# A change to a kernel

A Trainium2 kernel in Tile. Each change is traced through the code before it is run; then its result is given, and at the end why.

## The inputs

From the reference program:

~~~python
D_MODEL = 1024
BATCH = 1
SEQ = 512
DEPTH = 1
GRID_W = 64
CTX_LEN = 256
N_FOURIER_GROUPS = 4
FOURIER_GROUP_W = 128
FOURIER_W = N_FOURIER_GROUPS * FOURIER_GROUP_W
N_HEADS = 8
QK_NOPE = 64
QK_ROPE = 32
HEAD_QK = QK_NOPE + QK_ROPE
V_DIM = 64
Q_LORA = 256
KV_LORA = 128
MLA_W = N_HEADS * V_DIM
N_BRANCH = 2
D_FF = 4 * D_MODEL
D_IN = FOURIER_W + Q_LORA + KV_LORA + QK_ROPE + N_BRANCH * D_MODEL
ROPE_THETA = 10000.0
Q_BLOCK = 128
EPS = 1e-6
D_MIX = D_MODEL
D_CONV = D_MIX // 2
D_MLSTM = D_MIX - D_CONV
N_HEADS_2 = 4
HEAD_DIM = D_MLSTM // N_HEADS_2
CONV_WIDTH = 31
QK_CONV_WIDTH = 4
CHUNK = 128
N_GROUPS = 4
EXPERTS_PER_GROUP = 8
N_EXPERTS = N_GROUPS * EXPERTS_PER_GROUP
TOP_K = 2
D_EXPERT = D_MODEL // 2
MOE_BLOCK = 256
F_BIAS_LO = 3.0
F_BIAS_HI = 6.0
D_IN_2 = 2 * D_CONV + 4 * D_MLSTM + 2 * N_HEADS_2
_drawn_inputs = setup_inputs
def setup_inputs(seed=0):
    out = dict(first_inputs(seed))
    for name, value in second_inputs(seed + 1).items():
        if name != "x":
            out[name + "_2"] = value
    return out
def setup_inputs(seed=0):
    import zlib
    import numpy as np
    out = dict(_drawn_inputs(seed))
    spreads = {}
    factors = {'ctx': 3.928,
     'norm1_g': 4.459,
     'b_gate': 8.0,
     'q_norm_g': 8.0,
     'kv_norm_g': 8.0,
     'q_gain': 8.0,
     'k_gain': 8.0,
     'conv_b_2': 3.221,
     'conv_ln_g_2': 4.904,
     'conv_ln_b_2': 4.77,
     'qk_conv_b_2': 5.825,
     'mlstm_norm_g_2': 3.062,
     'norm_ffn_g_2': 2.908,
     'router_group_b_2': 8.0,
     'router_expert_b_2': 5.622,
     'final_norm_g_2': 2.806}
    for name, (base, spread) in spreads.items():
        noise = np.random.default_rng([zlib.crc32(name.encode()), seed]).standard_normal(out[name].shape)
        drawn = base * np.exp(spread * noise) if base else spread * noise
        out[name] = __import__('jax').numpy.asarray(drawn.astype(out[name].dtype))
    for name, factor in factors.items():
        out[name] = (out[name] * factor).astype(out[name].dtype)
    return out
~~~

## The kernel

This version passes the check below. Parts that the changes do not touch are left out, as marked.

~~~python
import math
from contextlib import ExitStack, contextmanager
import numpy as np
import concourse.bass as bass
import concourse.tile as tile
from concourse import mybir
from concourse._compat import with_exitstack
F32 = mybir.dt.float32
F32R = mybir.dt.float32r
BF = mybir.dt.bfloat16
I32 = mybir.dt.int32
AF = mybir.ActivationFunctionType
OP = mybir.AluOpType
AX = mybir.AxisListType
PSUM = bass.MemoryType.PSUM
DRAM = bass.MemoryType.DRAM
D = 1024
S = 512
NCTX = 256
KC = D // 128
# ... lines 21 to 27 left out
def dense_units():
    u = []
    u += [("kvq", k) for k in range(4)]
# ... lines 31 to 53 left out
ON_POOL = [("kvq", k) for k in range(4)]
# ... lines 55 to 63 left out
def _rope():
    rows = S // 64
    row = np.repeat(np.arange(rows, dtype=np.float32), 64)
    col = np.tile(np.arange(64, dtype=np.float32), rows)
    fr = (np.float32(10000.0) ** (-np.arange(8, dtype=np.float32) / np.float32(8))).astype(np.float32)
    ar, ac = row[:, None] * fr[None], col[:, None] * fr[None]
# ... lines 70 to 81 left out
NVEC = _n
ROW = {}
_n = 0
for _name, _w in [("qr", 32), ("qrp", 32), ("kr", 32), ("krp", 32), ("rb", 36), ("bv", 512), ("ffn", 1024),
                  ("fin", 1024)]:
    ROW[_name] = (_n, _n + _w)
    _n += _w
NROW = _n
def lay_out(p):
# ... lines 91 to 99 left out
    kvq = kt(np.concatenate([w_in[:, 768:896], w_in[:, 896:928], w_in[:, 512:768]], axis=1))
# ... lines 101 to 103 left out
    wif = np.zeros((D, 128), f)
# ... lines 105 to 107 left out
    def unit(d):
        k = d[0]
        if k == "kvq":
            return kvq[:, 2 * d[1]:2 * d[1] + 2]
        if k == "kvb":
            return kvb
        if k == "qb":
            return qb[:, d[1]]
        if k == "f":
            return mt(w_in[:, :512], d[1])
        if k == "gf":
            return mt(w_in[:, 928:1952], d[1])
        if k == "ga":
            return mt(w_in[:, 1952:], d[1])
        if k == "dftg":
            n = np.arange(128)[:, None]
            half = (1 - 2 * (n % 2)) / math.sqrt(S)
            return np.concatenate([cg, sg, half.astype(f), 0 * cg[:, :1]], axis=1)
        if k == "dfts":
            s = [slice(i * 128, i * 128 + 128) for i in (2 * d[1], 2 * d[1] + 1)]
            return np.concatenate([t[i][:, :256] for i in s for t in (cs, ss)], axis=1)
        if k in ("wf", "wo"):
            w = a["w_fourier"][0] if k == "wf" else a["w_mla_o"][0]
            return np.stack([mt(w, 2 * d[1]), mt(w, 2 * d[1] + 1)], axis=1)
        if k == "out":
            return mt(a["w_out"][0], d[1])
        if k == "up":
            return mt(a["w_up"][0], d[1])
        if k == "down":
            return mt(a["w_down"][0][d[1] * 1024:(d[1] + 1) * 1024], d[2])
        if k == "if":
            return mt(wif, 0)
        if k == "in2":
            return mt(w_in2[:, in2[d[1]]:], d[2])
        if k == "v":
            return kt(w_in2[:, 2048:2560])[:, 2 * d[1]:2 * d[1] + 2]
        if k == "out2":
            w = a["w_out_2"][0][512 * d[1]:512 * d[1] + 512]
            return np.stack([mt(w, 2 * d[2]), mt(w, 2 * d[2] + 1)], axis=1)
        raise KeyError(d)
    us = dense_units()
    wd = np.zeros(((len(us) + 1) // 2, 128, 2, 1024), f)
    for i, d in enumerate(us):
        b = np.asarray(unit(d)).reshape(128, -1)
        wd[i // 2, :, i % 2, :b.shape[1]] = b
    vec = np.zeros((128, NVEC), f)
    def put(n, b):
        lo, hi = VEC[n]
        vec[:b.shape[0], lo:hi] = b.reshape(b.shape[0], -1)
# ... lines 157 to 179 left out
    row = np.concatenate([
# ... lines 181 to 188 left out
    cst = np.zeros((128, 5, 128), f)
    cst[:, 0] = np.eye(128)
    cst[:, 1] = i[:, None] <= i[None, :]
    cst[:, 2] = np.where(i[:, None] > i[None, :], 1e30, 0.0)
    cst[:, 3] = i[None, :]
    cst[:, 4, 0:32] = 32 - i[:32]
    cst[:, 4, 32:36] = 4 - i[:4]
    cst[:, 4, 36] = i
    for r in range(2):
        cst[r::32, 4, 37 + r] = 1.0
    cst[:, 4, 39:47] = 128 * (i[:8] - 16)
    cst[:, 4, 112] = i // 32
    cst[:, 4, 80:112] = i[:, None] % 32 == i[None, :32]
    cst[:, 4, 48:80] = 31 - i[:32] + 1e5 * np.maximum(FIX - i[:32], 0)
# ... lines 203 to 206 left out
    return {
        "xT": kt(a["x"][0].T), "ctxT": kt(a["ctx"][0].T),
        "cv": np.stack([cols(a["c"][0]), cols(a["c_ctx"])], axis=1),
        "ada0": a["ada_w"][0][:, :2048].reshape(8, 128, 2, 8, 128).transpose(3, 1, 0, 2, 4),
        "ada_w": a["ada_w"][0][:, 2048:], "wd": wd, "vec": vec, "row": row, "rope": rope, "cst": cst, "rw": rw, "cw": cw,
# ... lines 212 to 214 left out
def mixer_kernel(ctx: ExitStack, tc: tile.TileContext, io, out, stop=None, dbg=None):
# ... lines 216 to 219 left out
    def opened(name, **kw):
        g = tc.tile_pool(name=name, bufs=1, reuse_waits="tile", **kw)
# ... lines 222 to 224 left out
    def closed(*names):
        for n in names:
            guards.pop(n).__exit__(None, None, None)
# ... lines 228 to 233 left out
    h3d = dp.tile([S, D], F32, name="h3d")
    x3d = dp.tile([S, D], F32, name="x3d")
    y2 = nc.dram_tensor("y2", (2 * S, D), F32, kind="Internal").ap()
# ... lines 237 to 252 left out
    vec = cp.tile([128, NVEC], F32, name="vec")
    cst = cp.tile([128, 5, 128], F32, name="cst")
    cv = cp.tile([128, 2, 8], F32, name="cv")
    rowa = cp.tile([128, ROW["rb"][1]], F32, name="rowa")
    ident = cst[:, 0]
    ones = cp.tile([128, 128], F32, name="ones")
    cmat = cp.tile([128, KC, 32], F32, name="cmat")
    def V(n, j=0, p=128):
        lo, hi = VEC[n]
        return vec[:p, lo + j:lo + j + 1]
    def VV(n, a=0, b=None):
        lo, hi = VEC[n]
        return vec[:, lo + a:(hi if b is None else lo + b)]
    units = dense_units()
    def after(a, b):
        tc.add_manual_dep(a.ins, b.ins.name, mybir.DependencyInfo(mybir.DependencyClass.Sync, mybir.DependencyReason.DATA),
                          reason="order of transfers")
# ... lines 270 to 275 left out
    class Stream:
        WB = 3
        LA = 2
        def __init__(self):
# ... lines 280 to 283 left out
            self.free = []
# ... lines 285 to 289 left out
            self.ub = {}
# ... lines 291 to 293 left out
        def add(self, src, what=None):
            self.items.append(src)
            return len(self.items) - 1
        def slot(self, i):
            j = i - self.first
            if i < 10 and i not in self.ub.values():
# ... lines 300 to 302 left out
            self.place[j] = self.free.pop(0)
            return self.take(self.place[j])
        def take(self, p):
            return ws.tile([128, 2048], F32, tag="w", name="w", bufs=self.WB) if p == "w" else p
        def issue(self, upto, queue=nc.sync):
# ... lines 308 to 310 left out
            while self.issued[x] <= min(upto, (self.first, len(self.items))[x] - 1):
# ... lines 312 to 314 left out
                if type(src) is tuple:
                    n, e, h = src
                    src = {"g": egv, "u": euv, "d": edv}[n]
                    src = src[e] if e < FIX else src[bass.ds(self.nth(e), 1)].rearrange("o p n -> (o p) n")
# ... lines 319 to 323 left out
                if x:
                    n = 6 if i - self.first > 17 and len(self.items) - i > 24 else 3
                    if i - n in self.loads:
                        after(d, self.loads[i - n])
# ... lines 328 to 338 left out
        def width(self, d):
            return {"kvq": 832, "qb": 768, "dftg": 258}.get(d[0], 1024)
        def prep(self, u):
            while self.prepped <= min(u, len(units) - 1):
# ... lines 343 to 346 left out
                w = self.block(self.ub[k // 2])[:, (k % 2) * 1024:(k % 2) * 1024 + n]
# ... lines 348 to 350 left out
                eng = pool if units[k] in ON_POOL else dve
                eng.tensor_tensor(l[:, :n], w, h[:, :n].bitcast(F32), op=OP.subtract)
                self.hl[k] = (h, l)
                self.prepped += 1
        def unit(self, *d):
            assert units[self.ui] == d, (units[self.ui], d)
            self.prep(self.ui + self.LA)
            self.ui += 1
            return self.hl.pop(self.ui - 1)
        def held(self, h, l, *d):
            k = self.ui
            assert units[k] == d and self.prepped == k, (units[k], d)
            n = self.width(d)
            w = self.block(self.ub[k // 2])[:, (k % 2) * 1024:(k % 2) * 1024 + n]
            act.copy(h, w)
            dve.tensor_tensor(l, w, h.bitcast(F32), op=OP.subtract)
            self.prepped += 1
            self.ui += 1
    st = Stream()
    ada_ap = io["ada_w"].rearrange("(k p) n -> k p n", p=128)
    nw = io["wd"].shape[0]
    wd = io["wd"].rearrange("n p a b -> n p (a b)")
    ada0 = io["ada0"].rearrange("c p k s n -> c p (k s n)")
    ada_blk = {}
    for c in range(KC):
        ada_blk[0, c] = st.add(ada0[c])
        if c in (0, 4):
            st.ub[c // 4] = st.add(wd[c // 3])
    for i in range(2, nw):
        if i == 10:
            for part in (1, 2):
                for k in range(KC):
                    ada_blk[part, k] = st.add(ada_ap[k][:, 2048 * part - 2048:2048 * part])
        st.ub[i] = st.add(wd[i])
    st.first = len(st.items)
    st.issued[1] = st.first
    egv, euv, edv = io["eg"], io["eu"], io["ed"]
    eblk = {}
    M0, Q0 = FIX + 8, FIX + 16
    def rows(e):
        return 128 if e < M0 else 64 if e < Q0 else 32
    def few(e):
        return rows(e) == 64
    def quad(e):
        return rows(e) == 32
    LASTS = 4
    seq = [0, Q0, 1]
    for n in range(M0 - FIX):
        seq += [Q0 + 1 + n, FIX + n]
    n = M0 - FIX + 1 + Q0
    mids = list(range(M0, Q0))
    seq += mids[:3] + list(range(n, NE - LASTS)) + mids[3:] + list(range(NE - LASTS, NE))
    assert sorted(seq) == list(range(NE))
# ... lines 404 to 416 left out
        dve.tensor_tensor(o, a, h.bitcast(F32), op=OP.subtract)
    NEWT = 1597463007.0
    def rsqrt(pool_, v, n, p=128):
        s = pool_.tile([128, 3, n], F32, name="nwt", tag=f"nwt{n}", bufs=2)
        y, t, w = (s[:p, i] for i in range(3))
        c = 3.0 / 8
        dve.tensor_scalar(y.bitcast(I32), v.bitcast(I32), -0.5, NEWT, op0=OP.mult, op1=OP.add)
        dve.tensor_tensor(t, y, y, op=OP.mult)
        dve.tensor_tensor(t, t, v, op=OP.mult)
        dve.scalar_tensor_tensor(w, t, -10.0 / 3, t, op0=OP.add, op1=OP.mult)
        dve.scalar_tensor_tensor(y, w, 5.0, y, op0=OP.add, op1=OP.mult)
        dve.tensor_tensor(t, y, y, op=OP.mult)
        dve.scalar_tensor_tensor(w, t, -0.5 * c ** 3, v, op0=OP.mult, op1=OP.mult)
        dve.scalar_tensor_tensor(y, w, 1.5 * c, y, op0=OP.add, op1=OP.mult)
        return y
    def out_dbg(name, t):
        if name in dbg:
            pool.dma_start(dbg[name], t)
    HX = opened("hx", side="right")
    R1 = opened("r1", side="right")
    st.start = R1
    xc = R1.tile([128, KC, 768], F32, name="xc")
    nc.sync.dma_start(cv, io["cv"])
    for h in range(4):
        k = slice(2 * h, 2 * h + 2)
        nc.sync.dma_start(xc[:, k, 0:512], io["xT"][:, k])
    pool.dma_start(cst, io["cst"])
    pool.dma_start(vec, io["vec"])
    dve.memset(ones, 1.0)
    dve.memset(cmat, 0.0)
    act.activation(cmat[:, :, 0:2], cv.rearrange("p s k -> p k s"), AF.Silu)
    st.issue(1)
    for h in range(2):
        k = slice(4 * h, 4 * h + 4)
        nc.sync.dma_start(xc[:, k, 512:768], io["ctxT"][:, k])
    st.issue(9)
    pool.dma_start(rowa, bass.AP(tensor=io["row"].tensor, offset=io["row"].offset, ap=[[0, 128], [1, ROW["rb"][1]]]))
    mod = cp.tile([128, 2, 48], F32, name="mod")
    class Ada:
        def __init__(self, part):
            self.part = part
            self.p = pside()
        def step(self, k):
            w = st.block(ada_blk[self.part, k])
            for nb in range(4):
                pe.matmul(self.p[32 * nb:32 * nb + 32, :], cmat[:, k, :], w[:, nb * 512:nb * 512 + 512],
                          start=(k == 0), stop=(k == KC - 1))
        def finish(self, pl):
            t = pl.tile([128, 512], F32, name="adat")
            act.copy(t, self.p)
            p2 = pmm(128, 4, 128)
            for j in range(4):
                pe.transpose(p2[:, j], t[:, j * 128:j * 128 + 128], ident)
            lo = 16 * self.part
            for s in range(1):
                dve.tensor_tensor(
                    mod[:, s, lo:lo + 16].rearrange("p (b j) -> p b j", b=4),
                    p2.rearrange("p j (b r) -> p b j r", r=32)[:, :, :, s],
                    VV("ada_b", lo, lo + 16).rearrange("p (b j) -> p b j", b=4), op=OP.add)
    pt = pbig(128, 2, 512)
    adat = {}
    s1 = cp.tile([128, 2, 8], F32, name="s1")
# ... lines 479 to 485 left out
    def ada_last(c):
        o = pt[:, c % 2, 256:260]
        for z in range(2):
            pe.matmul(o[:, 2 * z:2 * z + 2], adat[c][:, z * 128:z * 128 + 128], cst[:, 4, 37:39], start=True, stop=True)
# ... lines 490 to 494 left out
    def squares(lo, n):
        acc = R1.tile([128, n], F32, name=f"acc{n}")
        for k in range(KC):
            sq = acc if k == 0 else R1.tile([128, 512], F32, tag="sq", name="sq", bufs=3)[:, :n]
            act.activation(sq, xc[:, k, lo:lo + n], AF.Square)
# ... lines 500 to 502 left out
    def row_scales(acc, n, psq):
# ... lines 504 to 508 left out
        dve.tensor_scalar(ms, psq, 1.0 / D, EPS, op0=OP.mult, op1=OP.add)
# ... lines 510 to 514 left out
    def modulated(k, *parts):
        w = []
        for s in parts:
            lo, n, hH, hL = ((0, 512, hxH, hxL), (512, 256, hcH, hcL))[s]
            t = R1.tile([128, n], F32, tag=f"hxt{s}", name=f"hxt{s}", bufs=2)
            dve.scalar_tensor_tensor(t, xc[:, k, lo:lo + n], s1[:, s, k:k + 1], rstd[:, lo:lo + n], op0=OP.mult, op1=OP.mult)
            w.append((t, mod[:, s, k:k + 1], hH[:, k], hL[:, k]))
# ... lines 522 to 528 left out
    hxH = HX.tile([128, KC, 512], F32R, name="hxH")
    hxL = HX.tile([128, KC, 512], F32R, name="hxL")
    hcH = R1.tile([128, KC, 256], F32R, name="hcH")
    hcL = R1.tile([128, KC, 256], F32R, name="hcL")
    acc_t = [pmm(128, 416) for _ in range(4)]
    acc_c = pbig(128, 2, 512)
    def kvq_x(k, n0=0, n1=4):
        o = (k % 2) * 416
        wH, wL = kw[k // 2]
        for i in range(n0, n1):
            t = slice(i * 128, i * 128 + 128)
            mm3(acc_t[i], hxH[:, k, t], hxL[:, k, t], wH[:, o:o + 416], wL[:, o:o + 416], k == 0, k == KC - 1)
    def kvq_c(k):
        o = (k % 2) * 416
        wH, wL = kw[k // 2]
        for i in range(2):
            t = slice(i * 128, i * 128 + 128)
            mm3(acc_c[:, i, 0:256], hcH[:, k, t], hcL[:, k, t], wH[:, o:o + 256], wL[:, o:o + 256], k == 0, k == KC - 1)
    every = mybir.EngineType.PE, mybir.EngineType.Activation, mybir.EngineType.DVE
    def step(f, *args):
        with in_order(*every):
            return f(*args)
    st.LA = 0
    *_, acc = squares(0, 512)
    scales = row_scales(acc, 512, pmm(128, 4))
    next(scales)
    step(ada_first, 0)
    rs = step(next, scales)
    kw = [step(st.unit, "kvq", 0)]
    step(as_rows, rs, 0, 512, pmm())
    step(ada_last, 0)
    def turns(*gens):
        for _ in range(3):
            for g in gens:
                with in_order(*every):
                    next(g, None)
    turns(modulated(0, 0))
    csq = squares(512, 256)
    for _ in range(8):
        acc = step(next, csq)
    step(st.prep, 1)
    acc_t = [pmm(128, 416) for _ in range(4)]
    step(kvq_x, 0, 0, 2)
    step(ada_first, 1)
    step(kvq_x, 0, 2, 4)
    step(ada_last, 1)
    x1 = modulated(1, 0)
    step(next, x1)
    t = pbig(128, 2, 512)
    scales = row_scales(acc, 256, t[:, 0, 0:2])
    step(next, scales)
    rs = step(next, scales)
    step(ada_first, 2)
    step(next, x1)
    step(next, x1)
# ... lines 584 to 594 left out
    kw.append(step(st.unit, "kvq", 1))
# ... lines 596 to 601 left out
    for k in range(3, KC):
        if k % 2 and k + 1 < KC:
            kw.append(step(st.unit, "kvq", k // 2 + 1))
# ... lines 605 to 620 left out
    st.LA = 2
# ... lines 622 to 629 left out
    pool.dma_start(rope, io["rope"])
# ... lines 631 to 652 left out
    def lift(nm, src_h, src_l, dst):
        for u in range(4):
            wH, wL = st.unit(nm, u)
# ... lines 656 to 662 left out
    def fourier():
        for m in range(4):
            wH, wL = st.unit("f", m)
# ... lines 666 to 677 left out
        gH, gL = st.unit("dftg", 0)
# ... lines 679 to 696 left out
        for i in range(4):
# ... lines 698 to 700 left out
            if i % 2 == 0:
                tH, tL = st.unit("dfts", i // 2)
            aH, aL = AB.pop(i)
# ... lines 704 to 727 left out
    def tokens():
        PT_ = opened("tok", side="left")
        cg = PT_.tile([128, 2, 2, 4, 32], F32, name="cg")
        for s, (a, b) in enumerate((("qr", "qrp"), ("kr", "krp"))):
            for z, n in enumerate((a, b)):
                dve.tensor_tensor(cg[:, s, z], rope[:, z], rowa[:, None, ROW[n][0]:ROW[n][1]].to_broadcast([128, 4, 32]),
# ... lines 734 to 756 left out
        dve.tensor_tensor(krr[:, 4:6], kr[:, 4:6], rowa[:, None, ROW["kr"][0]:ROW["kr"][1]].to_broadcast([128, 2, 32]),
# ... lines 758 to 774 left out
        for i in range(6):
# ... lines 776 to 787 left out
            dve.tensor_reduce(kss[:, 8 * i:8 * i + 8], jk[:, 0:512].rearrange("p (h d) -> p h d", h=NH), AX.X, OP.add)
# ... lines 789 to 812 left out
        for i in range(4):
            p = pbig()
            t = slice(i * 128, i * 128 + 128)
            for z in range(2):
                n = slice(z * 384, z * 384 + 384)
                for k, (wH, wL) in enumerate((w0, w1)):
# ... lines 819 to 828 left out
            dve.tensor_reduce(qs, jk[:, 0:768].rearrange("p (h d) -> p h d", h=NH), AX.X, OP.add)
# ... lines 830 to 846 left out
    if stop == "D":
# ... lines 848 to 876 left out
    def softmax(p):
        m = AT.tile([128, 4], F32, name="sm", tag="sm", bufs=4)
        e = AT.tile([128, 768], F32, name="P", tag="P", bufs=3)
        dve.tensor_reduce(m[:, 1:2], p, AX.X, OP.max, negate=True)
# ... lines 881 to 900 left out
    def attention():
# ... lines 902 to 908 left out
        for i in range(n + LAG):
# ... lines 910 to 914 left out
            if i < n:
                E_[i] = softmax(P.pop(i))
            if i >= LAG:
                pr, qt, h = order[i - LAG]
                pts[h % 2] = AT.tile([128, 6, 128], F32, name="pT", tag="pT", bufs=4)
                turn(E_.pop(i - LAG), pts[h % 2])
# ... lines 921 to 933 left out
    def gemm_early(units, srcH, srcL, steps):
        ps = [pmm() for _ in units]
        order = [(u, k) for u in range(len(units)) for k in range(KC - 1)] + [(u, KC - 1) for u in range(len(units))]
        for n, (u, k) in enumerate(order):
# ... lines 938 to 946 left out
    def gated(nm, z, y, m, pl):
        p = gemm(st.unit(nm, m), hxH, hxL)
# ... lines 949 to 951 left out
    def beside():
        for part in (1, 2):
            a = Ada(part)
            for k in range(KC):
                a.step(k)
                if k % 2 == 0:
                    c = (part - 1) * 4 + k // 2
                    x = AT.tile([128, 512], F32, name="xk", tag="xk", bufs=2)
                    pool.dma_start(x, io["xT"][:, c])
# ... lines 961 to 984 left out
    LX = opened("lx")
    xT = LX.tile([128, KC, 512], F32, name="xT")
    act.dma_start(xT, io["xT"])
# ... lines 988 to 998 left out
    act.dma_start(rwg, io["rw"])
# ... lines 1000 to 1025 left out
    def scaled(nH, nL, m, g):
        act.activation(nH[:, m], xT[:, m], AF.Copy, scale=g)
        dve.scalar_tensor_tensor(nL[:, m], xT[:, m], g, nH[:, m].bitcast(F32), op0=OP.mult, op1=OP.subtract)
    for m in range(KC):
        p = gemm(st.unit("out", m), yH, yL)
        dve.scalar_tensor_tensor(xT[:, m], p, mod[:, 0, 16 + m:17 + m], xT[:, m], op0=OP.mult, op1=OP.add)
        add_sq(m, xT[:, m], acc, LM)
        scaled(nH, nL, m, s2[:, m:m + 1])
    closed("rz", "rm2", "rl", "rm", "rx")
    out_dbg("x1", xT)
# ... lines 1036 to 1042 left out
    def sums():
        got["r"] = row_rstd(acc, LM, D)
# ... lines 1045 to 1048 left out
    early = [st.unit("up", m) for m in range(2)]
    pre = gemm_early(early, nH, nL, {4: sums, 9: rows_out})
    pb = pbig()
    for m, (wH, wL) in enumerate(early):
        with in_order():
            for z, w in enumerate((wH, wL)):
# ... lines 1055 to 1060 left out
    with in_order():
        for m in range(len(early)):
# ... lines 1063 to 1065 left out
    for k in range(KC):
        t = RH.tile([128, 512], F32, name="h2t", tag="h2t", bufs=2)
        sh = mod[:, 0, 24 + k:25 + k]
        dve.scalar_tensor_tensor(t, xT[:, k], s2[:, k:k + 1], prs, op0=OP.mult, op1=OP.mult)
# ... lines 1070 to 1072 left out
    def up(m):
        r = UU.tile([128, 512], F32, name="ur", tag="ur", bufs=2)
        if m < len(early):
            dve.tensor_tensor(r, pre[m], got["rs"], op=OP.mult)
            act.activation(r, r, AF.Relu, bias=cb[:, m, 0:1])
        else:
            act.activation(r, gemm(st.unit("up", m), h2H, h2L), AF.Relu)
# ... lines 1080 to 1086 left out
    us = [up(m) for m in range(8)]
    acc = LM.tile([128, 512], F32, name="acc", tag="acc")
    for q in range(4):
        nx = [up(8 * q + 8)] if q < 3 else []
        uH, uL = [u[0] for u in us], [u[1] for u in us]
        for m in range(KC):
            wH, wL = st.unit("down", q, m)
            p = pmm()
            for k in range(8):
                c = slice(k * 128, k * 128 + 128)
                mm3(p, wH[:, c], wL[:, c], uH[k], uL[k], k == 0, k == 7)
            dve.scalar_tensor_tensor(xT[:, m], p, mod[:, 0, 40 + m:41 + m], xT[:, m], op0=OP.mult, op1=OP.add)
            if q == 3:
                add_sq(m, xT[:, m], acc, LM)
                if m == 0:
                    nH, nL = (RH.tile([128, KC, 512], F32R, name=n, tag=n) for n in ("h2H", "h2L"))
                scaled(nH, nL, m, V("norm_mix", m))
        us = nx + ([up(8 * q + 8 + m) for m in range(1, 8)] if q < 3 else [])
    closed("uu")
    out_dbg("x2", xT)
    if stop == "M":
        return
    XH = opened("xh")
    hH = XH.tile([128, KC, 512], F32R, name="hH")
    hL = XH.tile([128, KC, 512], F32R, name="hL")
    prs = pbig()[:, 0:512]
    early = [st.unit("in2", z, m) for z, m in (("a", 0), ("g", 0), ("a", 1), ("g", 1))[:2]]
    pre = gemm_early(early, nH, nL, {4: sums, 9: rows_out})
    closed("rh")
    for k in range(KC):
        t = LM.tile([128, 512], F32, name="sq", tag="sq", bufs=2)
        dve.scalar_tensor_tensor(t, xT[:, k], V("norm_mix", k), prs, op0=OP.mult, op1=OP.mult)
        split(hH[:, k], hL[:, k], t)
    RB = opened("rb", side="right")
    qkHL = [RB.tile([128, 2, 2, 512], F32R, name=f"qk{h}") for h in range(4)]
    vH = RB.tile([128, 4, 512], F32R, name="vH")
    vL = RB.tile([128, 4, 512], F32R, name="vL")
    sigo = RB.tile([128, 4, 512], F32, name="sigo")
    RB2 = opened("rb2", side="right")
    ccol = RB2.tile([128, 4, 4], F32, name="ccol")
    enm = RB2.tile([128, 4, 4], F32, name="enm")
    mrow = RB2.tile([4, 512], F32, name="mrow")
    RC1 = opened("rc1", side="right")
    cacc = RC1.tile([128, 4, 512], F32, name="cacc")
    RC = opened("rc", side="right")
    bv = RC.tile([128, 512], F32, name="bv")
    pool.dma_start(bv, bass.AP(tensor=io["row"].tensor, offset=io["row"].offset + ROW["bv"][0], ap=[[0, 128], [1, 512]]))
    cw = RC.tile([128, 4, NP], F32, name="cw")
    pool.dma_start(cw, io["cw"])
    tasks = []
    def run(n):
        for _ in range(min(n, len(tasks))):
            tasks.pop(0)()
    def conv_taps(c, u):
# ... lines 1141 to 1148 left out
        pool.tensor_tensor(dg, cst[:, 4, None, 80:112].to_broadcast([128, NP, 32]),
# ... lines 1150 to 1160 left out
    PER = 3
    def qk_tasks(m, xp):
        def fin(a):
            t = RC.tile([128, 512], F32, name="qt", tag="qt", bufs=1)
            act.activation(t, a, AF.Silu)
            split(qkHL[m % 4][:, m // 4, 0], qkHL[m % 4][:, m // 4, 1], t)
        def tap(j, a):
            w = VV("qk_w", 4 * m + j, 4 * m + j + 1)
            x = xp[:, 1 + j:1 + j + 512]
            if j == 0:
                dve.tensor_scalar(a, x, w, V("qk_b", m), op0=OP.mult, op1=OP.add)
            else:
                dve.scalar_tensor_tensor(a, x, w, a, op0=OP.mult, op1=OP.add)
        def whole():
            a = RC.tile([128, 512], F32, name="qa", tag="qa", bufs=2)
            for j in range(4):
                tap(j, a)
            fin(a)
        return [whole]
    def projected(z, m):
        n = 2 * m + (z == "g")
        if n >= len(early):
            return gemm(st.unit("in2", z, m), hH, hL)
        t = RC.tile([128, 512], F32, name="qa", tag="qa", bufs=2)
        dve.tensor_tensor(t, pre[n], got["rs"], op=OP.mult)
        return t
    for m in range(4):
        pa = projected("a", m)
        run(PER)
        pg = projected("g", m)
        run(PER)
        g = LM.tile([128, 512], F32, name="sq", tag="sq", bufs=2)
        act.activation(g, pg, AF.Sigmoid, bias=V("b_in", 4 + m))
        u = RC.tile([128, 546], F32, name="upad", tag="xp", bufs=3)
        pool.memset(u[:, 0:32], 0.0)
        dve.scalar_tensor_tensor(u[:, 32:544], pa, V("b_in", m), g, op0=OP.add, op1=OP.mult)
        tasks += conv_taps(m, u)
    p = gemm(st.unit("if", 0), hH, hL)
    run(PER)
    ir = sigo[:, 0]
    dve.tensor_scalar(ir[0:4], p[0:4], V("b_if")[0:4], None, op0=OP.add)
    dve.tensor_scalar(ir[32:36], p[32:36], V("b_if")[32:36], None, op0=OP.add)
    fr = ir[32:36]
    ra = sigo[:, 1]
    dve.scalar_tensor_tensor(ra[32:36], fr, -1.0, fr, op0=OP.mult, op1=OP.max)
    act.activation(ra[32:36], ra[32:36], AF.Exp, scale=-1.0)
    act.activation(ra[32:36], ra[32:36], AF.Ln, bias=1.0)
    dve.scalar_tensor_tensor(fr, fr, 0.0, ra[32:36], op0=OP.min, op1=OP.subtract)
    zr = sigo[:, 2]
    pool.memset(zr[32:36], 0.0)
    dve.tensor_tensor_scan(ra[32:36], fr, zr[32:36], 0.0, op0=OP.add, op1=OP.add)
    rb = sigo[0:4, 2]
    act.copy(rb, ra[32:36])
    cr = sigo[0:4, 3]
    dve.tensor_tensor(cr, ir[0:4], rb, op=OP.subtract)
    dve.tensor_tensor_scan(mrow, cr, cr, 0.0, op0=OP.max, op1=OP.max)
    dve.tensor_tensor(rb, rb, mrow, op=OP.add)
    def gate_cols():
        p = pmm(128, 2, 4, 4)
        for i in range(4):
            t = slice(i * 128, i * 128 + 128)
            pe.transpose(p[:, 0, i], cr[:, t], ident[0:4, 0:4])
            pe.transpose(p[:, 1, i], rb[:, t], ident[0:4, 0:4])
        dve.tensor_copy(ccol, p[:, 0])
        dve.tensor_copy(enm, p[:, 1])
    for m in range(4):
        for z, nm in enumerate("qk"):
            p = gemm(st.unit("in2", nm, m), hH, hL)
# ... lines 1229 to 1233 left out
            run(PER)
# ... lines 1235 to 1238 left out
    for u in range(4):
        wH, wL = st.unit("v", u)
# ... lines 1241 to 1246 left out
        run(PER)
    gate_cols()
    run(len(tasks))
# ... lines 1250 to 1253 left out
    def project_o(m):
        p = gemm(st.unit("in2", "o", m), hH, hL)
# ... lines 1256 to 1277 left out
    def head(h):
# ... lines 1279 to 1282 left out
        dve.tensor_tensor(md.rearrange("p (i t) -> p i t", i=4), mb.rearrange("p (i t) -> p i t", i=4),
                          cst[:, 2, None, :].to_broadcast([128, 4, 128]), op=OP.add)
# ... lines 1285 to 1295 left out
        def sT(i):
# ... lines 1297 to 1305 left out
            PS.append((pH, pL))
# ... lines 1307 to 1360 left out
    p = gemm(st.unit("in2", "o", 3), hH, hL)
# ... lines 1362 to 1378 left out
    def out2(z):
        for u in range(4):
            wH, wL = st.unit("out2", z, u)
            for mm_ in range(2):
# ... lines 1383 to 1387 left out
                dve.tensor_tensor(xT[:, m], xT[:, m], p, op=OP.add)
                if z:
                    add_sq(m, xT[:, m], acc3, LM)
# ... lines 1391 to 1400 left out
    closed("rt", "rc1", "rb2", "rb")
    WE = opened("we", side="right")
    st.free += [WE.tile([128, 2048], F32, name=f"we{i}") for i in range(7)] + 3 * ["w"]
    st.issue(st.first + 6)
    RE = opened("re", side="right")
    h3 = [RE.tile([128, D], F32, name=f"h3{i}") for i in range(4)]
# ... lines 1407 to 1413 left out
    nc.sync.dma_start(gB, bass.AP(tensor=io["row"].tensor, offset=io["row"].offset + ROW["ffn"][0], ap=[[0, 128], [1, D]]))
# ... lines 1415 to 1419 left out
    dve.tensor_copy(tri[:, 0], cst[:, 1])
# ... lines 1421 to 1423 left out
    def logits(k):
        pe.matmul(pl[64 * (k % 2):64 * (k % 2) + 36], rwg[:, k], xT[:, k], start=(k < 2), stop=(k > 5))
    x3w = []
    def token_rows(m):
        p = pmm(128, 4, 128)
        for i in range(4):
            pe.transpose(p[:, i], xT[:, m, i * 128:i * 128 + 128], ident)
# ... lines 1431 to 1433 left out
        x3w.append(nc.sync.dma_start(x3d.rearrange("(i p) d -> p i d", p=128)[:, :, c], t))
        pool.tensor_tensor(h, t, gB[:, None, c].to_broadcast([128, 4, 128]), op=OP.mult)
        x3w.append(nc.sync.dma_start(h3d.rearrange("(i p) d -> p i d", p=128)[:, :, c], h))
# ... lines 1437 to 1447 left out
    out_dbg("x3", xT)
# ... lines 1449 to 1458 left out
    dve.tensor_scalar(v3, psq, 1.0 / D, EPS, op0=OP.mult, op1=OP.add)
# ... lines 1460 to 1467 left out
    LE = opened("le")
    st.free += [LE.tile([128, 2048], F32, name=f"wm{i}") for i in range(6)]
# ... lines 1470 to 1477 left out
    dve.tensor_tensor(lg, lg, rowa[:, None, ROW["rb"][0]:ROW["rb"][1]].to_broadcast([128, 4, 36]), op=OP.add)
    def first_max(o, v, m, wrow, n, test):
# ... lines 1480 to 1482 left out
        dve.tensor_reduce(s, o, AX.X, OP.max)
# ... lines 1484 to 1486 left out
    w32, w4, pcol = cst[:, 4, 0:32], cst[:, 4, 32:36], cst[:, 4, 36:37]
    gm, se, m1, m2, g1_, g2_ = (q[:, j] for j in range(6))
    og = RQ.tile([128, 3, 4, 4], F32, name="og")
    dve.tensor_reduce(gm, gl, AX.X, OP.max)
# ... lines 1491 to 1495 left out
    dve.tensor_reduce(m1, em, AX.X, OP.max)
    first_max(oh[:, 0], em, m1, w32, 32, OP.is_equal)
    dve.scalar_tensor_tensor(em, oh[:, 0], -2e30, em, op0=OP.mult, op1=OP.add)
    dve.tensor_reduce(m2, em, AX.X, OP.max)
# ... lines 1500 to 1510 left out
    def fill_place(c, o, n):
        pool.tensor_tensor(c[:, :, 0], o, cst[:, 4, 39:47, None].to_broadcast([128, 8, n]), op=OP.mult)
# ... lines 1513 to 1519 left out
    dve.tensor_reduce(pos, big[:, 1:3], AX.X, OP.add)
# ... lines 1521 to 1523 left out
    dve.scalar_tensor_tensor(key, pc, 32.0, cst[:, 4, 48:80], op0=OP.mult, op1=OP.add)
    def queue_slots(b, A, at):
        for j in range(8):
            dve.tensor_scalar(A[:, j], cst[:, 3], at[:, j:j + 1], -1.0 - 128 * b, op0=OP.subtract, op1=OP.is_equal)
    def parts_of(A, n):
        return [(A[0], 0, n)] if len(A) == 1 else [(A[0], 0, Q0), (A[1], Q0, n)]
    def slots(b, keep, A, code, n):
# ... lines 1531 to 1541 left out
        holds.append(dve.tensor_copy(tx, lo))
        return tx, ty
    def slot_cols(b, keep, A, code, n):
# ... lines 1545 to 1549 left out
        dve.tensor_reduce(sc, pg.rearrange("p (v c) e -> p v e c", v=2), AX.X, OP.add)
        dve.tensor_tensor(sc[:, 1], sc[:, 0], sc[:, 1], op=OP.mult)
        return sc
    A0 = LE.tile([128, 8, 128], BF, name="A", tag="at")
# ... lines 1554 to 1560 left out
    dve.tensor_reduce(kc[:, 0:1], k4[:, 0], AX.X, OP.add)
    dve.tensor_scalar(k4[:, 1], key[0:32], kc[:, 0:1], None, op0=OP.is_gt)
    dve.tensor_reduce(kc[:, 1:2], k4[:, 1], AX.X, OP.add)
    dve.tensor_scalar(k4[:, 2], id32, kc[:, 1:2], None, op0=OP.mult)
    dve.tensor_scalar(k4[:, 3], cst[0:32, 3, 0:32], kc[:, 1:2], None, op0=OP.is_equal)
# ... lines 1566 to 1583 left out
    def at_rows(i, to):
# ... lines 1585 to 1587 left out
        return n, bass.IndirectOffsetOnAxis(ap=t[0:n, e:e + 1], axis=0)
    def quarters(t):
        return t.rearrange("t (q n) -> (t q) n", q=4)
    def gather(i):
        q = quad(seq[i])
        n, at = at_rows(i, "x")
        return pool.indirect_dma_start(out=xg(i)[0:n], out_offset=None, in_=quarters(h3d) if q else h3d, in_offset=at,
# ... lines 1595 to 1620 left out
    dve.tensor_reduce(se, og[:, 1], AX.X, OP.add)
# ... lines 1622 to 1649 left out
    WO = opened("wo", side="right")
    st.free += [WO.tile([128, 2048], F32, name=f"wm{i}") for i in range(6, 8)]
    st.order = order
# ... lines 1653 to 1655 left out
    for k, (n, e, h, j) in enumerate(eunits):
# ... lines 1657 to 1659 left out
    kept = [0]
    def fill():
        while passed[0] < len(by_use) and last_of[by_use[passed[0]]] < nu[0] - 2:
            st.free.append(st.place[by_use[passed[0]]])
            passed[0] += 1
        while st.issued[1] < len(st.items) and len(st.free) > kept[0]:
# ... lines 1666 to 1671 left out
    def by_count():
# ... lines 1673 to 1675 left out
        dve.tensor_reduce(rk, ohr, AX.X, OP.add)
        dve.tensor_tensor(ohr, cst[:, 3, None, 0:32].to_broadcast([128, 8, 32]), rk[:, :, None].to_broadcast([128, 8, 32]),
# ... lines 1678 to 1685 left out
        dve.tensor_reduce(pm, beyond, AX.X, OP.max)
# ... lines 1687 to 1689 left out
        for t in (tx, ty):
            dve.tensor_scalar(t[:, Q0:], t[:, Q0:], 4.0, cst[:, 4, 112:113], op0=OP.mult, op1=OP.add)
# ... lines 1692 to 1695 left out
        dve.tensor_reduce(pmx, pmt, AX.X, OP.max)
# ... lines 1697 to 1705 left out
    def gate_up(i):
# ... lines 1707 to 1723 left out
        if few(e):
            p = pmm()
            for kk in range(4):
                ws_ = eunit(), eunit()
                for z in range(2):
                    k = 2 * kk + z
                    for a, w in enumerate(ws_):
# ... lines 1731 to 1762 left out
    def down(i):
# ... lines 1764 to 1772 left out
                    pe.matmul(p[32 * q:32 * q + 32, 0:256], h[k], w[:, q * 256:q * 256 + 256], start=k == 0, stop=k == 3)
            if i >= NE - LASTS:
                n = 32 * (i - NE + LASTS)
                for q in range(4):
                    (dve.tensor_copy if q % 2 else act.copy)(yl[n:n + 32, q * 256:q * 256 + 256], p[32 * q:32 * q + 32, 0:256])
                return
            act.copy(y, p[:, 0:256])
        elif few(e):
            p = pmm()
            for k in range(4):
                w = eunit()
                for z in range(2):
                    pe.matmul(p[64 * z:64 * z + 64], h[k], w[:, z * 512:z * 512 + 512], start=k == 0, stop=k == 3)
            for z in range(2):
                act.copy(y[0:64, z * 512:z * 512 + 512], p[64 * z:64 * z + 64])
        else:
            py = pbig()
            for k in range(4):
                w = eunit()
                for z in range(2):
                    n = slice(z * 512, z * 512 + 512)
                    pe.matmul(py[:, n], h[k], w[:, n], start=k == 0, stop=k == 3)
            act.copy(y[:, 0:512], py[:, 0:512])
            dve.tensor_copy(y[:, 512:], py[:, 512:])
        n, at = at_rows(i, "y")
        z = 4 if quad(e) else 1
        scattered.append(pool.indirect_dma_start(out=quarters(y2) if z == 4 else y2, out_offset=at, in_=y[0:n], in_offset=None,
                                                 bounds_check=2 * z * S - 1, oob_is_err=False))
    def wait_for(a, b):
        tc.add_manual_dep(a.ins, b.ins.name, mybir.DependencyInfo(mybir.DependencyClass.Sync, mybir.DependencyReason.DATA),
                          reason="rows in DRAM")
    scattered = []
    gate_up(0)
    gather(1)
    def beyond_rows():
        rv = nc.values_load(last, min_val=0, max_val=S)
        with tc.If(rv > 0):
            OV = opened("ov", side="right")
            more = []
            fill_place(code, oh8, 32)
            fill_parts(code, oh8, 32)
            for b in range(4):
                A = A4
                queue_slots(b, A, beyond)
                more += [(*slots(b, OV, [A], code, 32), slot_cols(b, OV, [A], code, 32))]
            xt, x = h3[2:4]
            s = x[:, 0:512]
            ht = turned("hT", 4, 128)
            ow = [t[:, n:n + 512] for t in h3[0:2] for n in (0, 512)]
            used = [0]
            xt = xt.rearrange("p (k n) -> p k n", k=KC)
            with tc.For_i(0, NE, 1) as e:
                def piece(src, j):
                    t = ow[used[0] % 4]
                    used[0] += 1
                    act.dma_start(t, src[bass.ds(e, 1)].rearrange("o p n -> (o p) n")[:, j * 512:j * 512 + 512])
                    return t
                for b in range(4):
                    ic = OV.tile([128, 2], I32, name="oic", tag="oic", bufs=1)
                    for z in range(2):
                        dve.tensor_copy(ic[:, z:z + 1], more[b][z][:, bass.ds(e, 1)])
                    oc = OV.tile([128, 2], F32, name="occ", tag="occ", bufs=1)
                    dve.tensor_copy(oc[:, :, None], more[b][2][:, :, bass.ds(e, 1)])
                    dve.memset(x, 0.0)
                    pool.indirect_dma_start(out=x, out_offset=None, in_=h3d,
                                            in_offset=bass.IndirectOffsetOnAxis(ap=ic[:, 0:1], axis=0),
# ... lines 1839 to 1859 left out
                    pool.indirect_dma_start(out=y2, out_offset=bass.IndirectOffsetOnAxis(ap=ic[:, 1:2], axis=0),
                                            in_=x, in_offset=None, bounds_check=2 * S - 1, oob_is_err=False)
            closed("ov")
    fB = RE.tile([128, D], F32, name="fB")
    N0 = NE - LASTS
    assert quad(seq[N0]) and not quad(seq[N0 - 1]) and yt(N0 - 1) is h3[3]
    fs = WO.tile([128, 4], F32, name="fs")
    v = WO.tile([128, 4], F32, name="fv")
    lt = WO.tile([128, 4], F32, name="lt")
    X, Y = [], []
    def last_rows():
        ids = WO.tile([128, 1], I32, name="li")
        for n in range(LASTS):
            r = slice(32 * n, 32 * n + 32)
            e = seq[N0 + n]
            dve.tensor_copy(lt[r, 1:2], later["y"][r, e:e + 1])
        dve.tensor_tensor(lt[:, 1:2], lt[:, 1:2], cst[:, 4, 112:113], op=OP.subtract)
        dve.tensor_scalar(lt[:, 1:2], lt[:, 1:2], 0.25, None, op0=OP.mult)
        dve.tensor_scalar(lt[:, 2:3], lt[:, 1:2], S - 0.5, -float(S), op0=OP.is_ge, op1=OP.mult)
        dve.tensor_tensor(lt[:, 0:1], lt[:, 1:2], lt[:, 2:3], op=OP.add)
        dve.tensor_copy(ids, lt[:, 1:2])
        return ids
    def final_loads():
        for i in range(4):
            X.append(st.take(st.free.pop(0)))
            Y.append(st.take(st.free.pop(0)))
            r = slice(i * 128, i * 128 + 128)
            nc.sync.dma_start(X[i][:, 0:D], x3d[r])
            for z, o in enumerate((X[i][:, D:], Y[i][:, 0:D])):
                ld = nc.sync.dma_start(o, y2[z * S + i * 128:z * S + i * 128 + 128])
                for f in scattered + [none]:
                    wait_for(ld, f)
    def sums_of_rows(a):
        for i in range(a, a + 2):
            x = X[i][:, 0:D]
            dve.tensor_tensor(x, x, X[i][:, D:], op=OP.add)
            dve.tensor_tensor(x, x, Y[i][:, 0:D], op=OP.add)
    halves = [slice(z * 512, z * 512 + 512) for z in range(2)]
    gathered = 3
    for i in range(NE):
        if i == N0:
            beyond_rows()
            yl = h3[0]
            pick = h3[1][:, 0:512].rearrange("p (i t) -> p i t", i=4)
            for n in range(4):
                dve.tensor_scalar(pick[:, n], cst[:, 3], lt[:, 0:1], -128.0 * n, op0=OP.subtract, op1=OP.is_equal)
        if i:
            gate_up(i)
        if i + 1 < NE:
            xpose(i + 1)
        if i:
            down(i - 1)
        hidden_T(i)
        while gathered < NE and gathered <= i + 4 and (quad(seq[gathered]) or wide[wide.index(gathered) - 2] <= i + 1):
            if gathered >= N0:
                pool.memset(xg(gathered), 0.0)
            gather(gathered)
            gathered += 1
        if i == 6:
            act.dma_start(frow, io["row"][0, ROW["fin"][0]:ROW["fin"][0] + D].rearrange("(z n) -> z n", z=2))
            ids = last_rows()
            pool.memset(fB, 0.0)
            none = pool.indirect_dma_start(out=y2, out_offset=bass.IndirectOffsetOnAxis(ap=ids[:, 0:1], axis=0), in_=fB,
                                           in_offset=None, bounds_check=2 * S - 1, oob_is_err=False)
        if i == 8:
            p = pbig()
            for z, n in enumerate(halves):
                pe.matmul(p[:, n], ident[0:2, z:z + 1].to_broadcast([2, 128]), frow, start=True, stop=True)
            act.copy(fB, p)
        if i == N0 - 2:
            kept[0] = 8
        if i == N0 + 1:
            assert len(st.free) >= 8
            kept[0] = 0
            final_loads()
        if i > N0 + 1:
            sums_of_rows(2 * (i - N0 - 2))
        if i == NE - 1:
            P = [pbig() for _ in range(2)]
            P = [[p[:, n] for n in halves] for p in P] + [[pmm() for _ in halves]]
            for m in range(3):
                for z, n in enumerate(halves):
                    pe.matmul(P[m][z], ident, X[m][:, n], start=True, stop=False)
    down(NE - 1)
    P.append([pmm() for _ in halves])
    for m in range(4):
        for z, n in enumerate(halves):
            pe.matmul(P[m][z], pick[:, m], yl[:, n], start=m == 3, stop=True)
    x3 = X[3][:, 0:D]
    for z, n in enumerate(halves):
        dve.tensor_tensor(x3[:, n], x3[:, n], P[3][z], op=OP.add)
    ss = WO.tile([128, 4, 2], F32, name="ss")
    for m in range(4):
        o = Y[m][:, D:]
        for z, n in enumerate(halves):
            act.activation(o[:, n], P[m][z] if m < 3 else x3[:, n], AF.Square, accum_out=ss[:, m, z:z + 1])
        if m % 2:
            a = slice(m - 1, m + 1)
            dve.tensor_tensor(fs[:, a], ss[:, a, 0], ss[:, a, 1], op=OP.add)
            dve.tensor_scalar(v[:, a], fs[:, a], 1.0 / D, EPS, op0=OP.mult, op1=OP.add)
            r = rsqrt(WO, v[:, a], 2)
            for k in range(m - 1, m + 1):
                o = Y[k][:, D:]
                for z, n in enumerate(halves):
                    dve.scalar_tensor_tensor(o[:, n], P[k][z] if k < 3 else x3[:, n], r[:, k - m + 1:k - m + 2], fB[:, n],
                                             op0=OP.mult, op1=OP.mult)
                nc.sync.dma_start(out[0, k * 128:k * 128 + 128, :], o)
_OUT = ((1, S, D), "float32")
def kernel(**inputs):
    import concourse.bacc as _bacc
    from concourse.bass_utils import run_bass_kernel_spmd as _run
    nc = _bacc.Bacc("TRN2", target_bir_lowering=False, num_devices=1)
    arrays, io = {}, {}
    for name, a in lay_out(inputs).items():
        a = np.ascontiguousarray(a)
        arrays[f"in_{name}_dram"] = a
        io[name] = nc.dram_tensor(f"in_{name}_dram", a.shape, mybir.dt.from_np(a.dtype), kind="ExternalInput").ap()
    out = nc.dram_tensor("out_0_dram", _OUT[0], mybir.dt.from_np(np.dtype(_OUT[1])), kind="ExternalOutput").ap()
    with tile.TileContext(nc, schedule_with_timeline_sim=True) as tc:
        mixer_kernel(tc, io, out)
    r = _run(nc, [arrays], core_ids=[0])
    return r.results[0]["out_0_dram"]
~~~

## The check

Each version is built for the chip and then run in the instruction-level simulator with its race detector on. The run must end, and the outputs must be finite and agree with the reference within bounds. A version can fail by a data race, a semaphore race, a deadlock, NaN or inf, wrong values, a read of memory that it has not written, or a refusal by the build. The simulator fills memory that was never written with NaN and refuses most reads of bytes that still belong to an earlier tile. Tile gives a tile its slot at its first write; tiles of one tag take their slots in the order in which the code first writes them, while other ready work may be reordered; a deadlock over slots is found when the kernel is built.

## Change 1, to the kernel above

~~~diff
--- before.py
+++ after.py
@@ -1796,7 +1796,7 @@
             dve.tensor_copy(y[:, 512:], py[:, 512:])
         n, at = at_rows(i, "y")
         z = 4 if quad(e) else 1
-        scattered.append(pool.indirect_dma_start(out=quarters(y2) if z == 4 else y2, out_offset=at, in_=y[0:n], in_offset=None,
+        scattered.append(pool.indirect_dma_start(out=quarters(y2) if z == 4 else y2, out_offset=at, in_=y[0:n], in_offset=None, compute_op=OP.add,
                                                  bounds_check=2 * z * S - 1, oob_is_err=False))
     def wait_for(a, b):
         tc.add_manual_dep(a.ins, b.ins.name, mybir.DependencyInfo(mybir.DependencyClass.Sync, mybir.DependencyReason.DATA),
~~~

### Trace

1. There is one hunk, in `down(i)`. The scatter `pool.indirect_dma_start(out=quarters(y2) if z == 4 else y2, out_offset=at, in_=y[0:n], ...)` gains `compute_op=OP.add`. It touches the DRAM tensor `y2`, shape (1024, 1024) F32, and the SBUF rows `y[0:n]`. Indices, bounds (`2 * z * S - 1`, so 1023 or 4095), tags and the list `scattered` stay the same. No tile, PSUM bank or explicit semaphore is added.

2. Is the operand legal? The DMA is issued from `pool`, which is GpSimd. The Trainium skill's DMA page ties accumulate during DMA to the software descriptor path, which is GpSimd. Source `y` goes to F32 `y2`, with a plain `OP.add`. Nothing printed makes this a refusal. `compute_op` is not used elsewhere in the printed code, so its exact builder checks stay unseen.

3. What does the destination now do? A plain scatter only wrote the row of `y2`. With an add, the engine reads the old row, adds `y`, and writes the sum. The first trip shows it: `down(0)` runs at i = 1, with `seq[0] = 0` and `rows(0) = 128`. Up to 128 rows of `y2` named by `at_rows(0, "y")` become old row + `y`. The question is who wrote the old rows.

4. Printed writers of `y2`. Its declaration is `y2 = nc.dram_tensor("y2", (2 * S, D), F32, kind="Internal").ap()`, with no initial data. The printed writers are the scatter in `down`, the scatter in `beyond_rows` (inside `tc.If(rv > 0)`), and `none = pool.indirect_dma_start(out=y2, ..., in_=fB, ...)` issued at i == 6 after `pool.memset(fB, 0.0)`. Could `none` be a whole clear? Its `ids` has shape [128, 1], filled from four groups of 32 by `dve.tensor_copy(lt[r, 1:2], later["y"][r, e:e + 1])` with e = `seq[N0 + n]`. It names at most 128 of the 1024 rows, those of the last four experts.

5. Could an omitted line clear `y2`? Lines 237 to 252 are left out, as are others. The purpose of `none` weighs against a clear: the last four experts return from `down` before the scatter, their rows go through `yl` and `pick`, and zeros are put in their rows of `y2` so that `sums_of_rows` can add them. With a cleared tensor that write would be pointless. The passing design therefore depends on each row being written by a plain overwrite.

6. Middle trip: an expert with `few(e)` has n = 64, and its scatter adds 64 rows onto their old contents. A `quad` expert uses `quarters(y2)`, 4096 quarter rows, with 128 partitions. Each (token, choice) belongs to one expert, so these rows are also reached for the first time. None of them coincides with the zeros of `none`, whose rows belong to the last experts. At i = NE - 1, `down` returns early for the last four, so no add occurs there.

7. Does the bad value reach the output? `final_loads` reads `y2[z * S + i * 128:...]` into `X[i][:, D:]` and `Y[i][:, 0:D]`. Then `sums_of_rows` does `dve.tensor_tensor(x, x, X[i][:, D:], op=OP.add)` and the same with `Y[i]`. The simulator fills unwritten memory with NaN, so NaN + y = NaN enters `X`. It passes to `P[m][z]` through the identity matmul, then to the `Square` activation, `rsqrt` and `out`. No mask stands between.

8. Could ordering fail first? An accumulate beside another access of the same bytes loses data unless the earlier DMA is awaited, by the skill's DMA page. Here the normal scatters and `none` have disjoint rows, since each token-choice pair has one destination. Slots beyond an expert's rows carry indices meant for the bounds check with `oob_is_err=False`; the lines that make them are left out. The loads wait through `for f in scattered + [none]: wait_for(ld, f)`, unchanged. How the detector treats a dynamic read-modify-write footprint against the other scatters cannot be read here, so a race remains possible but unproved.

9. Deadlock: the scatter's sources and waits are unchanged, and it needs no additional slot. The dependence on earlier writes of `y2`, if added, runs forward in program order. That is no cycle.

10. Weighing: the certain fault is the add onto rows of `y2` that no printed line has written, beginning with expert 0. In the simulator the old value is NaN rather than a trapped address, and the access is in bounds. The forecast is NaN in the scattered rows and the output; a report as an unwritten read or as a race comes behind it.

Verdict before the run: it produces NaN or inf (chance of passing: 4 in 100).

### Result

The version produced NaN or inf.

~~~text
NonfiniteError: y2 has 129024 nan elements, 98.4375%
~~~

## Trying a fix

Steps 3 to 5 and 7 found this fault. The 129024 nan elements of `y2` are 126 rows of 1024; as 98.4375%, they belong to a 131072-element access, 128 rows. A repair needs zeros under every row, ordered before each scatter and `none`.

~~~diff
--- before.py
+++ after.py
@@ -1799,4 +1799,5 @@
         scattered.append(pool.indirect_dma_start(out=quarters(y2) if z == 4 else y2, out_offset=at, in_=y[0:n], in_offset=None, compute_op=OP.add,
                                                  bounds_check=2 * z * S - 1, oob_is_err=False))
+        wait_for(scattered[-1], zeroed)
     def wait_for(a, b):
         tc.add_manual_dep(a.ins, b.ins.name, mybir.DependencyInfo(mybir.DependencyClass.Sync, mybir.DependencyReason.DATA),
@@ -1862,4 +1863,6 @@
             closed("ov")
     fB = RE.tile([128, D], F32, name="fB")
+    pool.memset(fB, 0.0)
+    zeroed = nc.sync.dma_start(y2.rearrange("(i p) d -> p i d", p=128), fB[:, None, :].to_broadcast([128, 8, D]))
     N0 = NE - LASTS
     assert quad(seq[N0]) and not quad(seq[N0 - 1]) and yt(N0 - 1) is h3[3]
@@ -1919,7 +1922,7 @@
             act.dma_start(frow, io["row"][0, ROW["fin"][0]:ROW["fin"][0] + D].rearrange("(z n) -> z n", z=2))
             ids = last_rows()
-            pool.memset(fB, 0.0)
             none = pool.indirect_dma_start(out=y2, out_offset=bass.IndirectOffsetOnAxis(ap=ids[:, 0:1], axis=0), in_=fB,
                                            in_offset=None, bounds_check=2 * S - 1, oob_is_err=False)
+            wait_for(none, zeroed)
         if i == 8:
             p = pbig()
~~~

One transfer writes 8 * 128 = 1024 zero rows before `down(0)`, and every accumulating scatter and `none` waits for it, so each add starts from 0. `fB` stays zero until its copy at i == 8, and no tile is added. The risks are the earlier first write of `fB`, the broadcast source, and a detector that treats unordered adds on disjoint rows as a race. These seem smaller than the fault that is closed. Chance of passing: 80 in 100.

The patched version passed the check.

The run confirms zeros ordered before the adds as a cure; the patched version was not run on a chip. `compute_op` stays. `none` now writes zeros over zeros, so "needs zeros under every row" asks too much: only rows that are added to need them. The plain scatter in `beyond_rows` has no wait of its own on `zeroed`. Whether other waits already order it after the zeros rests partly on left-out lines, and its branch is not shown to have run.

## Why change 1 failed

The deciding rule comes from the Trainium skill's DMA page: an accumulating DMA reads its destination and writes it later. The check supplies NaN for bytes never written. Before the change the plain scatter took in no old row, which protected these lines. A chip would be harmed too: each sum takes in whatever the buffer held, and no printed line of the failing version makes that zero.

The message does not name the access. A load in `final_loads` fits, where two clean rows could be ones that `none` zeroed. That load needs the same initial zeros.

The trace in hindsight. The forecast of NaN was right. Steps 3 and 4 decided it, and both hold: the add needs an old row, and the printed writers of `y2` do not supply one.

Step 7 is incomplete: the identity matmul covers `for m in range(3)`, while `X[3]` goes through `x3`. The message shows the NaN on `y2`, likely before that path.

Step 5 inferred from the purpose of `none` that the left-out lines hold no clear, and the failing run agrees for the rows it reports. Step 2 left the builder's acceptance of `compute_op` open; the passing run of the patched version, which keeps it, settles that for this build. Step 8 left a race possible. With the patch in place the detector reported none between the adds on this input.

To carry over. When a scatter is changed from overwrite to accumulate, list every writer of its destination and check that each addressed row is initialised before its first add.
